# A change to a kernel

A Trainium2 kernel in raw Bass. Each change is traced through the code before it is run; then its result is given, and at the end why.

## The inputs

From the reference program:

~~~python
D_MODEL = 1024
BATCH = 1
SEQ = 256
DEPTH = 2
DEC_BATCH = 1
DEC_SEQ = 32
PAST_LEN = 512
CHUNK = 64
PLE_DIM = 256
MLA_HEADS = 8
NOPE_DIM = 64
ROPE_DIM = 32
V_DIM = 64
Q_LORA = 384
KV_LORA = 256
ROPE_THETA = 10000.0
Q_BLOCK = 128
ATTN_SCALE = (NOPE_DIM + ROPE_DIM) ** -0.5
HG_HEADS = 4
HG_DK = 128
HG_DV = 128
HG_FDIM = HG_HEADS * HG_DK
HG_IDIM = HG_HEADS * HG_DV
HG_BLOCK = 16
N_GROUPS = 4
EXPERTS_PER_GROUP = 8
N_EXPERTS = N_GROUPS * EXPERTS_PER_GROUP
TOP_K = 2
D_EXPERT = 512
MOE_BLOCK = 128
DN_ALPHA = (2 * DEPTH) ** 0.25
DN_BETA = (8 * DEPTH) ** -0.25
EPS = 1e-6
SPLITS = (Q_LORA, KV_LORA, ROPE_DIM, HG_FDIM, HG_FDIM, HG_IDIM, HG_IDIM, D_MODEL, D_MODEL)
D_IN = Q_LORA + KV_LORA + ROPE_DIM + 2 * HG_FDIM + 2 * HG_IDIM + 2 * D_MODEL
kernel_name = 'hybrid_mla_hgrn2_hmoe_stream_step'
~~~

The reference program's inputs, by name, type and shape:

~~~text
x_prompt: float32 [1, 256, 1024]
x_sample: float32 [1, 32, 1024]
p_prompt: float32 [2, 1, 256, 256]
p_sample: float32 [2, 1, 32, 256]
cache_ckv: float32 [2, 1, 512, 256]
cache_krope: float32 [2, 1, 512, 32]
state_hgrn: float32 [2, 1, 4, 128, 128]
ln0_g: float32 [1024]
ln0_b: float32 [1024]
w_in: float32 [2, 1024, 4768]
q_norm: float32 [2, 384]
w_uq: float32 [2, 384, 768]
kv_norm: float32 [2, 256]
w_uk: float32 [2, 256, 8, 64]
w_uv: float32 [2, 256, 8, 64]
hg_lb: float32 [2, 512]
hg_norm: float32 [2, 512]
w_br_a: float32 [2, 512, 1024]
w_br_b: float32 [2, 512, 1024]
w_out: float32 [2, 1024, 1024]
ln1_g: float32 [2, 1024]
ln1_b: float32 [2, 1024]
w_router_group: float32 [2, 1024, 4]
w_router_expert: float32 [2, 1024, 32]
w_e_gate: float32 [2, 32, 1024, 512]
w_e_up: float32 [2, 32, 1024, 512]
w_e_down: float32 [2, 32, 512, 1024]
w_ple: float32 [2, 256, 1024]
w_ple_gate: float32 [2, 1024, 1024]
ln2_g: float32 [2, 1024]
ln2_b: float32 [2, 1024]
~~~

## The kernel

This version passes the check below. Parts that the changes do not touch are left out, as marked.

~~~python
import numpy as np
import concourse.bass as bass
from concourse import mybir
from contextlib import ExitStack
F32 = mybir.dt.float32
I32 = mybir.dt.int32
U32 = mybir.dt.uint32
ALU = mybir.AluOpType
ACT = mybir.ActivationFunctionType
AX = mybir.AxisListType
D = 1024
SEQ, DEC, PAST = 256, 32, 512
DEPTH = 2
# ... lines 14 to 18 left out
EXPERTS, GROUPS, PER_GROUP = 32, 4, 8
# ... lines 20 to 25 left out
P = 128
NT = [128, 128, 32]
T0 = [0, 128, 256]
T = 288
KEYS = PAST + DEC
LEVELS = 7
RING, SLOT = 8, 2048
# ... lines 33 to 35 left out
QUAD, QUADS, CAP = 4, EXPERTS // 4, 32
# ... lines 37 to 40 left out
def constants():
# ... lines 42 to 60 left out
    for i in range(3):
        pos = (np.arange(P) + (T0[i] if i < 2 else PAST)).astype(np.float32)
        ang = pos[:, None] * inv[None, :].astype(np.float32)
        cs, sn = np.cos(ang), np.sin(ang)
        c[:, C_ROPE + 64 * i:C_ROPE + 64 * (i + 1)] = np.concatenate([cs, cs, -sn, sn], 1)
    return c
def mask_rows():
    r = np.zeros((2, 2, SEQ), np.float32)
# ... lines 69 to 72 left out
def chunk_order(a):
    return np.ascontiguousarray(a.reshape(a.shape[:-1] + (P, 8)).swapaxes(-1, -2).reshape(a.shape))
# ... lines 75 to 100 left out
PIECES = weight_pieces()
MOE_PIECES = [(w, h, e) for w in ("eg", "eu", "ed") for h in range(2) for e in range(QUAD)]
LAYER_PIECES = len(PIECES) + QUADS * len(MOE_PIECES)
OFF = dict(cq=(0, 384), kv=(384, 672), f=(672, 1184), q=(1184, 1696), i=(1696, 2208), g=(2208, 2720),
# ... lines 105 to 123 left out
def gated_tensor_jobs():
    out = []
    main, side = 0, 0
    def enter(*jobs):
        nonlocal main
        for job in jobs:
            out.append((job, main % 6))
            main += 1
    def gates(place):
        nonlocal side
        for job in gates_done_at(place):
            out.append((job, 6 + side % 2))
# ... lines 136 to 155 left out
MIX_JOBS = [(("wo", 0, 2), 0), (("wo", 1, 2), 1), (("wo", 0, 0), 2), (("wo", 1, 0), 3), (("t1", 2, 0), 4), (("t1", 2, 1), 5),
            (("rt", 2), 7), (("t1", 0, 0), 0), (("t1", 0, 1), 1), (("wo", 0, 1), 6), (("rt", 0), 3),
            (("rk", 2), 4), (("rk", 0), 5), (("wo", 1, 1), 2), (("t1", 1, 0), 0), (("t1", 1, 1), 1), (("rt", 1), 3),
            (("pl", 0, 2), 2), (("pg", 0, 2), 5), (("rk", 1), 4), (("XT0", 0), 6), (("XT0", 1), 7), (("cnt",), 3)]
MIX_ORDER = [2, 0, 1]
# ... lines 161 to 167 stand in the diff
    tokens = [(("XT", 0), 2), (("XT", 1), 3)] if g < QUADS - 1 else []
    combine = [(job, b) for job, b in zip(COMBINE_JOBS, (7, 0, 1, 2, 3))]
    j = [(("G",), 0)] + plain(0, 1, 2, 3) + ([(("ST0",), 4)] if g == 0 else []) + [(("U",), 1)] + plain(1, 0, 7, 0)
# ... lines 171 to 176 stand in the diff
    if g < QUADS - 1:
        j += [(("ST",), 4)]
    return j
class Book:
    def __init__(self):
# ... lines 182 to 188 left out
        for layer in range(DEPTH):
# ... lines 190 to 193 left out
            for g in range(QUADS):
                for job, b in expert_jobs(g):
                    enter((layer,) + job if job[0] in ("pl", "pg", "ST0") else (layer, "moe", g) + job, b)
# ... lines 197 to 204 left out
        self.eng, self.sem, self.n = eng, sem, 0
    def step(self, ins):
        self.n += 1
        ins.then_inc(self.sem, 1)
        self.eng.wait_ge(self.sem, self.n)
# ... lines 210 to 226 left out
def expert_slots(dense):
# ... lines 228 to 234 left out
    for k in range(QUADS * len(MOE_PIECES)):
        half = first_g + k // QUAD
# ... lines 237 to 239 left out
        out.append(i)
        if i != LNW_SLOT:
            turns.append((half, i))
    return out
def first_released(n):
    layer, k = divmod(n, LAYER_PIECES)
    return len(PIECES) <= k < len(PIECES) + QUAD
def in_blocks(n):
    return BEFORE[n] is not None and first_released(BEFORE[n])
def place_pieces():
    slots, fills, before = [], [], []
    count, last = [0] * SLOTS, [None] * SLOTS
    dense = list(range(RING))
    for layer in range(DEPTH):
        order = [dense[k % RING] for k in range(len(PIECES))]
        order += expert_slots(dense)
        for i in order:
            slots.append(i)
            before.append(last[i])
            count[i] += 2 if last[i] is not None and first_released(last[i]) else 1
            fills.append(count[i])
# ... lines 261 to 263 left out
SLOT_OF, FILLS, BEFORE = place_pieces()
LNW_PIECES = [divmod(SLOT_OF[layer * LAYER_PIECES:].index(LNW_SLOT) - len(PIECES), len(MOE_PIECES)) for layer in range(DEPTH)]
assert all(g == 0 and MOE_PIECES[i][0] == "eu" for g, i in LNW_PIECES)
def spare_slots(layer):
    first = layer * LAYER_PIECES + len(PIECES)
    last = {SLOT_OF[first + k]: divmod(k, len(MOE_PIECES)) for k in range(QUADS * len(MOE_PIECES))}
    out = [i - RING for i, (g, k) in sorted(last.items())
           if RING <= i < RING + ARENA_SLOTS and g == QUADS - 1 and MOE_PIECES[k][0] != "ed"]
    assert len(out) > QUAD
    return out[0:QUAD + 1]
SPARE = [spare_slots(layer) for layer in range(DEPTH)]
# ... lines 275 to 277 left out
def build(nc, x_prompt, x_sample, p_prompt, p_sample, cache_ckv, cache_krope, state_hgrn,
# ... lines 279 to 284 left out
    with ctx:
        def sb(name, cols, dt=F32):
            return ctx.enter_context(nc.sbuf_tensor(name, [P, cols], dt))
        def sem(name):
            return ctx.enter_context(nc.semaphore(name))
# ... lines 290 to 294 left out
        def x_chunks(t, first=0, n=D):
# ... lines 296 to 305 left out
        sm = sb("small", 192)
# ... lines 307 to 309 left out
        def carve(start, *shape):
            n = int(np.prod(shape))
# ... lines 312 to 325 left out
        Y = 4320
        qT = carve(Y, HEADS, 256)
        qTs = carve(Y + 2048, HEADS, 32)
        ckv = carve(Y + 2304, 3, KVL)
        ckvT = carve(Y + 3072, 2, T)
        krp = carve(Y + 3648, 3, QK)
        kT = carve(Y + 3936, HEADS, 256)
        fw = carve(Y + 3936, 3, 512)
        val = carve(Y + 5984, 2, 512)
        qlatT = carve(Y + 5984, 2, 256)
        latT = carve(Y + 6496, 2, 256)
        Z = Y + 7008
# ... lines 338 to 360 left out
        mg = carve(H, 3, D)
# ... lines 362 to 370 left out
        acc = carve(0, 2, D)
        acc2 = carve(2 * D, 2 * P)
# ... lines 373 to 375 left out
        selT = carve(3648, T)
# ... lines 377 to 385 left out
        hidT = carve(6080, 4, 128)
        ye = [hid, eh]
        acc_s = carve(4544, D)
        arena_w = [carve(FIRST_SLOT + i * SLOT, SLOT) for i in range(ARENA_SLOTS)]
        extra_w = [[arena_w[i] for i in SPARE[layer][0:QUAD]] for layer in range(DEPTH)]
        more_homes = [arena_w[SPARE[layer][QUAD]] for layer in range(DEPTH)]
        more_hidT = [home[:, 0:512].rearrange("p (c t) -> p c t", c=4) for home in more_homes]
# ... lines 393 to 402 left out
        suf = cst[:, C_SUF:C_SUF + P]
        tri = cst[:, C_TRI:C_TRI + P]
        ones = cst[:, C_ONE:C_ONE + P]
        iota = cst[:, C_IOTA:C_IOTA + 32]
# ... lines 407 to 413 stand in the diff
        ssk = sm[:, 24:27]
        mx = sm[:, 32:48]
        nb = sm[:, 48:64]
        psum_ = sm[:, 64:80]
        prec = sm[:, 80:96]
        oss = sm[:, 96:108]
        mvs = sm[:, 108:114]
        bend = sm[:, 116:128]
        banks = [ctx.enter_context(nc.psum_tensor(f"bank{b}", [P, 512], F32)) for b in range(BANKS)]
        ring_full = [sem(f"ring_full{i}") for i in range(SLOTS)]
        halves_used = sem("halves_used")
        last_full = sem("last_full")
        block_used = sem("block_used")
        matmuls_done = sem("matmuls_done")
        bank_emptied = [sem(f"bank_emptied{b}") for b in range(BANKS)]
        consts_in = sem("consts_in")
        ident_in = sem("ident_in")
        ln0_in = sem("ln0_in")
        x_in = sem("x_in")
# ... lines 433 to 444 left out
        ln_var = sem("ln_var")
# ... lines 446 to 481 left out
        more_weights = sem("more_weights")
# ... lines 483 to 488 left out
        def job_done(eng, key):
            eng.wait_ge(matmuls_done, book.number(key))
        def job_read(eng, key):
            eng.wait_ge(bank_emptied[book.bank(key)], book.uses(key) + 1)
        def emptied(ins, key):
            return ins.then_inc(bank_emptied[book.bank(key)], 1)
        def bank(key):
            return banks[book.bank(key)]
        def further_passes(eng, layer, turn, body, each_pass=None):
            eng.wait_ge(counts_out, layer + 1)
            fullest = eng.value_load(counts[0:1, 0:1], min_val=0, max_val=T)
            with eng.If(fullest > CAP):
                with eng.Fori(1, MAX_PASS) as k:
                    if each_pass:
                        each_pass()
                    with eng.Fori(0, QUADS) as g:
# ... lines 505 to 518 left out
        def by_chunks(layer):
            return layer < DEPTH - 1
        def sums(layer, t, j):
            if t == 2:
                return acc2[:, P * j:P * j + P]
            return acc[:, t, 512 * j:512 * j + 512]
        def for_sums(layer, t, b):
            return b[:, 0:held(t)]
        def slot(n):
            i = SLOT_OF[n]
            if i < RING:
                return ring[:, i * SLOT:(i + 1) * SLOT]
            if i == LEVEL_SLOT:
                return cst[:, C_LEV:C_LEV + SLOT]
            if i == LB_SLOT:
                return lbr[:, :]
            if i == LNW_SLOT:
                return early
            return xTw[:, 0:SLOT] if i == XT_SLOT else arena_w[i - RING]
# ... lines 538 to 543 left out
        def _(sp):
            def wait_used(n):
                layer, k = divmod(n, LAYER_PIECES)
                if k < len(PIECES):
                    job_done(sp, (layer,) + last_use(PIECES[k]))
# ... lines 549 to 559 stand in the diff
                sp.dma_start(dst, src).then_inc(ring_full[SLOT_OF[n]], 16)
            def await_slot(n):
                layer, k = divmod(n, LAYER_PIECES)
                i = SLOT_OF[n]
                if i >= RING and (BEFORE[n] is None or BEFORE[n] < layer * LAYER_PIECES):
                    if i == LEVEL_SLOT:
                        job_read(sp, (layer, "A", 2, HH - 1, 0))
                    elif i == XT_SLOT:
                        job_done(sp, (layer, "pg", 1, 2))
                    elif i == LNW_SLOT:
                        sp.wait_ge(ln_out, 3 * (2 * layer + 1) + 3)
                    else:
                        job_done(sp, (layer, "mT", 2, 1))
                        sp.wait_ge(stored, 16 * 8 * (layer + 1))
                elif BEFORE[n] is not None:
                    wait_used(BEFORE[n])
            for t in range(3):
                src = x_prompt[0, T0[t]:T0[t] + P, :] if t < 2 else x_sample[0]
                sp.dma_start(x[0:NT[t], t, :], src).then_inc(x_in, 16)
            sp.dma_start(lnw[:, 0, :], ln0_g.partition_broadcast(P)).then_inc(ln0_in, 16)
            sp.dma_start(lnw[:, 1, :], ln0_b.partition_broadcast(P)).then_inc(ln0_in, 16)
            sp.dma_start(ident, consts[:, C_ID:C_ID + P]).then_inc(ident_in, 16)
            for layer in range(DEPTH):
# ... lines 583 to 589 stand in the diff
                    src = experts[w][g * QUAD + e:g * QUAD + e + 1, :, h, :].rearrange("e p n -> p e n")
                    load(layer * LAYER_PIECES + len(PIECES) + k, 1, SLOT, src)
                def load_blocks(ks):
                    for c in range(2):
# ... lines 594 to 600 stand in the diff
                            n = layer * LAYER_PIECES + len(PIECES) + k
                            src = experts[w][g * QUAD + e, :, h, D * c:D * c + D]
                            sp.dma_start(slot(n)[:, D * c:D * c + D], src).then_inc(ring_full[SLOT_OF[n]], 16)
                def load_last(ks):
                    for c in range(2):
                        for k in ks:
                            g, i = divmod(k, len(MOE_PIECES))
                            w, h, e = MOE_PIECES[i]
                            n = layer * LAYER_PIECES + len(PIECES) + k
                            if c == 0:
                                await_slot(n)
                            src = experts[w][g * QUAD + e, :, h, D * c:D * c + D]
                            sp.dma_start(slot(n)[:, D * c:D * c + D], src).then_inc(last_full if c else ring_full[SLOT_OF[n]], 16)
                early_pieces = ARENA_SLOTS + 2
                for key in PIECES:
                    n = piece_number(layer, key)
                    if key == ("pg", 1, 1):
                        for k in range(early_pieces):
                            load_expert(k)
                    name = key[0]
                    if layer and key == ("uq", 0):
                        wait_used(LEVELS_GONE)
                        sp.dma_start(cst_c[:, C_LEV:C_END], consts[:, C_LEV:C_END]).then_inc(consts_in, 16)
                    if n == RING // 2:
                        sp.dma_start(cst_c[:, C_ID + P:C_END], consts[:, C_ID + P:C_END]).then_inc(consts_in, 16)
# ... lines 626 to 628 left out
                    elif name in ("ga", "gb"):
                        a = OFF[name][0] + 512 * key[1]
                        load(n, 4, 512, win[:, 4 * key[2]:4 * key[2] + 4, a:a + 512])
                    elif name == "uq":
                        load(n, 3, 384, w_uq[layer].rearrange("(p c) n -> p c n", c=3)[:, :, 384 * key[1]:384 * key[1] + 384])
                    elif name in ("uk", "uv"):
                        w = w_uk if name == "uk" else w_uv
                        load(n, 2, 512, w[layer].rearrange("(p c) h n -> p c (h n)", c=2))
                    elif name in ("bra", "brb"):
                        w = w_br_a if name == "bra" else w_br_b
                        load(n, 4, 512, w[layer].rearrange("(c p) n -> p c n", p=P)[:, :, 512 * key[1]:512 * key[1] + 512])
                    elif name in ("wo", "pg"):
                        w = w_out if name == "wo" else w_ple_gate
                        v = w[layer].rearrange("(c p) n -> p c n" if name == "wo" else "(p c) n -> p c n", c=8)
                        load(n, 4, 512, v[:, 4 * key[2]:4 * key[2] + 4, 512 * key[1]:512 * key[1] + 512])
                    else:
# ... lines 645 to 656 stand in the diff
            pool.wait_ge(zeroed, 1)
            pool.memset(eps_col, EPS).then_inc(eps_set, 1)
            def load_ln(k, g_row, b_row):
                pool.wait_ge(ln_out, 3 * k)
                pool.dma_start(lnw[:, 0, :], g_row.partition_broadcast(P)).then_inc(lnw_in, 16)
                pool.dma_start(lnw[:, 1, :], b_row.partition_broadcast(P)).then_inc(lnw_in, 16)
            for layer in range(DEPTH):
# ... lines 664 to 675 left out
                for t in range(3):
                    job_read(pool, (layer, "kv", t))
                    dst = ckv_p[layer, 0, T0[t]:T0[t] + P, :] if t < 2 else ckv_s[layer, 0]
                    pool.dma_start(dst, ckv[0:NT[t], t, :]).then_inc(stored, 16)
                    pool.wait_ge(kr_out, 3 * layer + t + 1)
                    dst = krope_p[layer, 0, T0[t]:T0[t] + P, :] if t < 2 else krope_s[layer, 0]
# ... lines 682 to 702 left out
                job_done(pool, (layer, "moe", 0, "U"))
                load_ln(2 + 2 * layer, ln2_g[layer], ln2_b[layer])
                pool.wait_ge(stored, 16 * 8 * (layer + 1))
            for t in range(3):
                pool.wait_ge(ln_out, 3 * 2 * DEPTH + t + 1)
                dst = y_prompt[0, T0[t]:T0[t] + P, :] if t < 2 else y_sample[0]
                pool.dma_start(dst, x[0:NT[t], t, :]).then_inc(stored, 16)
            pool.wait_ge(stored, 16 * (8 * DEPTH + 3))
        @block.tensor
        def _(pe):
            def open_bank(key):
                if book.uses(key):
                    pe.wait_ge(bank_emptied[book.bank(key)], book.uses(key))
                return bank(key)
            def arrived(n):
                pe.wait_ge(ring_full[SLOT_OF[n]], 16 * FILLS[n])
            def done(ins, n=1):
                return ins.then_inc(matmuls_done, n)
            def mm(out, lhsT, rhs, first, last):
                return pe.matmul(out, lhsT, rhs, start=first, stop=last, skip_group_check=True)
            def project(layer, key, tiles, lhs, width, names, blocks=4, turned=None):
                ns = [piece_number(layer, nm) for nm in names]
                for n in ns:
                    arrived(n)
                for t in tiles:
                    b = open_bank((layer,) + key + (t,))
                    k = 0
                    for n in ns:
                        w = slot(n)[:, 0:blocks * width].rearrange("p (c n) -> p c n", c=blocks)
                        for c in range(blocks):
                            if turned and c == 0:
                                job_read(pe, (layer, turned, t, k // blocks))
                            first, last = k == 0, k == blocks * len(ns) - 1
                            tokens = lhs[:, k, T0[t]:T0[t] + NT[t]]
                            for cols, out in cuts(b, t, width):
                                ins = mm(out, tokens, w[:, c, cols], first, last)
                            k += 1
                    done(ins)
            def project_half(layer, key, t, lhs, names, h):
                n = piece_number(layer, names[h])
                arrived(n)
                b = open_bank((layer,) + key + (t,)) if h == 0 else bank((layer,) + key + (t,))
                w = slot(n).rearrange("p (c n) -> p c n", c=4)
                for c in range(4):
                    ins = mm(b[0:NT[t], :], lhs[:, 4 * h + c, T0[t]:T0[t] + NT[t]], w[:, c, :], h + c == 0, h + c == 4)
                if h == 1:
                    done(ins)
            def transposes(layer, key, parts, wait=None):
                b = open_bank((layer,) + key)
                for a, m, src in parts:
                    ins = pe.transpose(b[0:m, a:a + src.shape[0]], src, ident[0:src.shape[0], 0:src.shape[0]])
                done(ins)
# ... lines 755 to 759 left out
            for layer in range(DEPTH):
# ... lines 761 to 1017 left out
                def plain_low(j, t):
                    n = piece_number(layer, ("pl",))
                    arrived(n)
                    w = slot(n).rearrange("p (c n) -> p c n", c=2)
                    b = open_bank((layer, "pl", j, t))
                    for c in range(2):
                        for cols, out in cuts(b, t):
                            ins = mm(out, pT[:, c, T0[t]:T0[t] + NT[t]],
                                     w[:, c, 512 * j + cols.start:512 * j + cols.stop], c == 0, c == 1)
                    done(ins)
# ... lines 1028 to 1036 left out
                def rank(t):
                    pe.wait_ge(route_out, 3 * layer + MIX_ORDER.index(t) + 1)
                    b = open_bank((layer, "rk", t))
                    for k, s in enumerate(MIX_ORDER[0:MIX_ORDER.index(t)]):
                        mm(b[0:NT[t], 0:32], ones[0:NT[s], 0:NT[t]], route[0:NT[s], s, :], k == 0, False)
                    done(mm(b[0:NT[t], 0:32], tri[0:NT[t], 0:NT[t]], route[0:NT[t], t, :], t == MIX_ORDER[0], True))
                def gather_first(tiles):
                    for h in range(2):
                        key = (layer, "XT0", h)
                        b = open_bank(key) if tiles[0] == MIX_ORDER[0] else bank(key)
                        for t in tiles:
                            for c in range(4):
                                k = 4 * h + c
                                ins = mm(b[:, c * P:(c + 1) * P], x[0:NT[t], t, k * P:k * P + P], sel[0:NT[t], t, :],
                                         t == MIX_ORDER[0] and c == 0, t == MIX_ORDER[2])
                        if tiles[-1] == MIX_ORDER[2]:
                            done(ins)
# ... lines 1054 to 1071 left out
                pe.wait_ge(sel_out, QUADS * layer + 1)
                gather_first((1,))
                b = open_bank((layer, "cnt"))
                for t in range(3):
                    ins = mm(b[0:1, 0:32], ones[0:NT[t], 0:1], route[0:NT[t], t, :], t == 0, t == 2)
                done(ins)
                def combine_sample(b, choice=selT, rows=ye):
                    for j in range(2):
                        for e in range(4):
                            ins = mm(b[DEC * e:DEC * e + DEC, P * j:P * j + P], choice[:, T0[2]:T], rows[j][:, P * e:P * e + P], True, True)
                    return ins
                def gather(keys):
                    for h in range(2):
                        b = open_bank(keys[h])
                        for t in range(3):
                            for c in range(4):
                                k = 4 * h + c
                                ins = mm(b[:, c * P:(c + 1) * P], x[0:NT[t], t, k * P:k * P + P], sel[0:NT[t], t, :],
                                         t + c == 0, t == 2)
                        done(ins)
                def transpose_choice(key):
                    b = open_bank(key)
                    for t in range(3):
                        ins = pe.transpose(b[:, T0[t]:T0[t] + NT[t]], selw[0:NT[t], t, :], ident[0:NT[t], 0:NT[t]])
                    done(ins)
                def more(g, n):
                    phase = lambda ins: ins.then_inc(more_matmuls, 1)
                    pe.wait_ge(more_chosen, n + 1)
                    for h in range(2):
                        for c in range(4):
                            k = 4 * h + c
                            for t in range(3):
                                mm(banks[h][:, c * P:(c + 1) * P], x[0:NT[t], t, k * P:k * P + P], sel[0:NT[t], t, :], t == 0, t == 2)
                    for t in range(3):
                        ins = pe.transpose(banks[2][:, T0[t]:T0[t] + NT[t]], selw[0:NT[t], t, :], ident[0:NT[t], 0:NT[t]])
                    phase(ins)
                    pe.wait_ge(more_read, n * 5 + 1)
                    for m in range(2):
                        for h in range(2):
                            pe.wait_ge(more_weights, n * 384 + 64 * (2 * m + h + 1))
                            for c in range(4):
                                for e in range(QUAD):
                                    ins = mm(banks[3 + m][32 * e:32 * e + 32, :], xeT[:, 4 * h + c, 32 * e:32 * e + 32],
                                             extra_w[layer][e][:, c * 512:(c + 1) * 512], h + c == 0, h + c == 4)
                            phase(ins)
                    pe.wait_ge(more_read, n * 5 + 2)
                    for c in range(4):
# ... lines 1119 to 1131 stand in the diff
                        for j in range(2):
                            mm(banks[2 * t + j][:, :], more_selT[layer][:, T0[t]:T0[t] + P], (hid, more_eh[layer])[j], True, True)
                    phase(combine_sample(banks[4], more_selT[layer], (hid, more_eh[layer])))
                    pe.wait_ge(more_read, n * 5 + 5)
                first = layer * LAYER_PIECES + len(PIECES)
                for g in range(QUADS):
                    key = lambda *k: (layer, "moe", g) + k
                    tokens = [key("XT", h) for h in range(2)]
                    def first_layer(name, m):
                        b = open_bank(key(name))
                        for h in range(2):
                            if name == "G":
                                job_read(pe, (layer, "XT0", h) if g == 0 else (layer, "moe", g - 1, "XT", h))
                            ns = [first + len(MOE_PIECES) * g + 8 * m + 4 * h + e for e in range(QUAD)]
                            for n in ns:
                                arrived(n)
                            for c in range(4):
                                for e in range(QUAD):
                                    ins = mm(b[32 * e:32 * e + 32, :], xeT[:, 4 * h + c, 32 * e:32 * e + 32],
                                             slot(ns[e])[:, c * 512:(c + 1) * 512], h + c == 0, h + c == 4)
                                if name == "G" and g == 0 and h == 0 and c == 1:
                                    ins.then_inc(block_used, 1)
                            if h == 0:
                                ins.then_inc(halves_used, 1)
                        done(ins)
                    first_layer("G", 0)
                    if g == 0:
                        plain(0, 1)
                        pe.wait_ge(selw_out, QUADS * layer + 1)
                        transpose_choice((layer, "ST0"))
                    first_layer("U", 1)
                    if g == 0:
                        plain(1, 0)
                    elif g < QUADS - 1:
                        pe.wait_ge(sel_out, QUADS * layer + 2 + g)
                        gather(tokens)
                    job_read(pe, key("U"))
                    b = open_bank(key("hT"))
                    for c in range(4):
                        ins = pe.transpose(b[:, c * P:(c + 1) * P], hid[:, c:DE:4], ident)
                    done(ins)
                    job_read(pe, key("hT"))
                    if g == QUADS - 1:
                        for job in COMBINE_JOBS + [("Y", 0), ("Y", 1), ("XT", 0), ("XT", 1)]:
# ... lines 1176 to 1208 stand in the diff
                        gather(tokens)
                    if g < QUADS - 1:
                        pe.wait_ge(selw_out, QUADS * layer + 2 + g)
                        transpose_choice(key("ST"))
        @block.scalar
        def _(act):
# ... lines 1215 to 1219 left out
            def layer_norm(k, tiles=range(3)):
                for t in tiles:
                    act.wait_ge(ln_var, ln_place(k, t))
                    n = NT[t]
                    rstd(ln_rs[0:n, t:t + 1], mvs[0:n, 2 * t + 1:2 * t + 2], 1.0, n, ln_rstd)
            def read_x(key_name, layer, t, halves):
                for h in halves:
# ... lines 1227 to 1229 left out
                    emptied(act.copy(xT[:, 4 * h:4 * h + 4, T0[t]:T0[t] + NT[t]], src), key)
            def norm_and_turn(k, layer, behind_first=None):
                for t in range(3):
                    layer_norm(k, (t,))
                    if layer < DEPTH:
# ... lines 1235 to 1244 left out
            for layer in range(DEPTH):
# ... lines 1246 to 1291 left out
                def early_gate(name, j, t):
                    key, w = (layer, name, j, t), held(t)
                    job_done(act, key)
                    emptied(act.copy(dict(ga=gate_a, gb=gate_b)[name][j][t][:, 0:w], bank(key)[:, 0:w]), key)
# ... lines 1296 to 1300 left out
                for t in range(3):
# ... lines 1302 to 1304 left out
                    emptied(act.copy(ckvT[:, :, T0[t]:T0[t] + NT[t]], src), key)
# ... lines 1306 to 1378 left out
                emptied(act.copy(aT[:, :, T0[2]:T], bank(key)[:, 0:128].rearrange("p (c t) -> p c t", c=4)), key)
# ... lines 1380 to 1396 left out
                for t in range(3):
# ... lines 1398 to 1426 left out
                    emptied(act.copy(oT[:, :, T0[t]:T0[t] + n], bank(key)[:, :].rearrange("p (h t) -> p h t", h=HH)[:, :, 0:n]), key)
                for name, j, t in GATE_ORDER:
                    z = dict(ga=gate_a, gb=gate_b)[name][j][t][:, 0:held(t)]
# ... lines 1430 to 1441 left out
                for t in MIX_ORDER:
                    n = NT[t]
                    act.wait_ge(route_e, 3 * layer + MIX_ORDER.index(t) + 1)
# ... lines 1445 to 1448 left out
                def read_tokens(key):
                    job_done(act, key)
                    emptied(act.copy(xeT[:, 0:4, :], bank(key)[:, :].rearrange("p (c t) -> p c t", c=4)), key)
                def read_choice(key):
# ... lines 1453 to 1459 stand in the diff
                        for e in range(QUAD):
                            src = experts[r // 2][bass.ds(g * QUAD + e, 1), :, r % 2, :].rearrange("e p n -> p (e n)")
                            act.dma_start(extra_w[layer][e], src).then_inc(more_weights, 16)
                        if r == 2:
                            act.activation(more_eh[layer], banks[3][:, :], ACT.Silu).then_inc(more_gated, 1)
                for g in range(QUADS):
                    key = (layer, "moe", g, "G")
# ... lines 1467 to 1472 left out
                    elif g < QUADS - 1:
                        read_tokens((layer, "moe", g, "XT", 0))
                    key = (layer, "moe", g, "hT")
                    job_done(act, key)
                    emptied(act.copy(hidT[:, :, :], bank(key)[:, :].rearrange("p (c t) -> p c t", c=4)), key)
                    if g == QUADS - 1:
                        further_passes(act, layer, turn, more)
                        logs_and_exps()
                    key = (layer, "moe", g, "Y", 0)
                    job_done(act, key)
                    emptied(act.copy(ye[0], bank(key)[:, :]), key)
                    if g == 0:
# ... lines 1485 to 1487 left out
                        read_tokens((layer, "moe", g, "XT", 0))
                    if g < QUADS - 1:
                        read_choice((layer, "moe", g, "ST"))
# ... lines 1491 to 1496 left out
                    ins.then_inc(sample_moved, 1)
                norm_and_turn(2 + 2 * layer, layer + 1, move_sample)
        @block.vector
        def _(dve):
# ... lines 1501 to 1514 stand in the diff
                parts = [slice(0, 512), slice(512, 1024)] if first_half else [slice(0, 1024)]
                for cols in parts:
                    ins = dve.scalar_tensor_tensor(src[0:n, cols], src[0:n, cols], mvs[0:n, 2 * t:2 * t + 1], lnw[0:n, 0, cols],
                                                   ALU.subtract, ALU.mult)
# ... lines 1519 to 1526 left out
            def read_x(key_name, layer, dst, tiles=range(3)):
                for t in tiles:
# ... lines 1529 to 1532 left out
                    emptied(dve.tensor_copy(dst[:, 4:8, T0[t]:T0[t] + n], src), key)
# ... lines 1534 to 1549 left out
            for layer in range(DEPTH):
# ... lines 1551 to 1599 left out
                for t in range(3):
# ... lines 1601 to 1604 left out
                    dve.tensor_copy(cqT[:, :, T0[t]:T0[t] + n], b[:, 0:384].rearrange("p (c t) -> p c t", c=3)[:, :, 0:n])
                    if t < 2:
                        ins = dve.tensor_copy(kT[NOPE:QK, :, T0[t]:T0[t] + P], bcast(b[NOPE:QK, 384:512], 1, HEADS))
# ... lines 1608 to 1740 left out
                def gate_ready(name, j, t):
                    dve.wait_ge(early_gates, 12 * layer + GATE_ORDER.index((name, j, t)) + 1)
# ... lines 1743 to 1797 left out
                def choose_tile(t, ranks):
                    n = NT[t]
                    s4 = sel[0:n, t, :].rearrange("p (e s) -> p e s", e=QUAD)
                    return dve.tensor_tensor(s4, bcast(places[0:n, :], 1, QUAD), bcast(ranks, 2, CAP), ALU.is_equal)
                def place_tile(t):
                    key = (layer, "rk", t)
                    job_done(dve, key)
                    ins = choose_tile(t, bank(key)[0:NT[t], 0:QUAD])
# ... lines 1806 to 1825 left out
                def choose(first):
                    for t in range(3):
                        ins = choose_tile(t, posm[0:NT[t], t, first])
                    return ins
                def weigh(first):
                    for t in range(3):
                        n = NT[t]
                        s4 = sel[0:n, t, :].rearrange("p (e s) -> p e s", e=QUAD)
                        w4 = selw[0:n, t, :].rearrange("p (e s) -> p e s", e=QUAD)
                        ins = dve.tensor_tensor(w4, s4, bcast(wsel[0:n, t, first], 2, CAP), ALU.mult)
# ... lines 1836 to 1840 left out
                for t in range(3):
# ... lines 1842 to 1844 left out
                    dve.wait_ge(route_v, 3 * layer + MIX_ORDER.index(t) + 1)
# ... lines 1846 to 1852 left out
                dve.wait_ge(sel_out, QUADS * layer + 1)
                weigh(slice(0, QUAD)).then_inc(selw_out, 1)
                key = (layer, "cnt")
                job_done(dve, key)
                step(dve.reduce_max(rsm[0:1, 0, 1:9], bank(key)[0:1, 0:32].rearrange("p (q e) -> p q e", e=QUAD), AX.X))
# ... lines 1858 to 1872 left out
                def add_job(g, job):
                    key = (layer, "moe", g) + job
                    a, src = acc2, bank(key)[:, 0:2 * P]
                    if job[1] < 2:
# ... lines 1877 to 1887 stand in the diff
                        ins = dve.tensor_scalar(posm[0:NT[t], t, :], posm[0:NT[t], t, :], float(-CAP), None, ALU.add)
                    dve.drain()
                def more(g, n):
                    choose(bass.ds(g * QUAD, QUAD))
                    dve.drain()
                    weigh(bass.ds(g * QUAD, QUAD)).then_inc(more_chosen, 1)
                    dve.wait_ge(more_matmuls, n * 9 + 2)
                    for h in range(2):
                        dve.tensor_copy(xeT[:, 4 * h:4 * h + 4, :], banks[h][:, :].rearrange("p (c t) -> p c t", c=4))
                    dve.tensor_copy(more_selT[layer][:, 0:T], banks[2][:, 0:T]).then_inc(more_read, 1)
                    dve.wait_ge(more_gated, n + 1)
                    dve.wait_ge(more_matmuls, n * 9 + 6)
                    dve.tensor_tensor(hid[:, :], more_eh[layer], banks[4][:, :], ALU.mult).then_inc(more_read, 1)
                    dve.wait_ge(more_matmuls, n * 9 + 7)
                    dve.tensor_copy(more_hidT[layer][:, :, :], banks[5][:, :].rearrange("p (c t) -> p c t", c=4)).then_inc(more_read, 1)
                    dve.wait_ge(more_matmuls, n * 9 + 9)
                    dve.tensor_copy(hid[:, :], banks[6][:, :])
                    dve.tensor_copy(more_eh[layer], banks[7][:, :]).then_inc(more_read, 1)
                    dve.wait_ge(more_matmuls, n * 9 + 10)
                    for t in range(2):
                        for j in range(2):
                            a = sums(layer, t, j)
                            dve.tensor_tensor(a, a, for_sums(layer, t, banks[2 * t + j]), ALU.add)
                    a = acc2
                    dve.tensor_tensor(a, a, banks[4][:, 0:2 * P], ALU.add).then_inc(more_read, 1)
                    dve.wait_ge(more_read, n * 5 + 5)
                gated(0, 2)
                for g in range(QUADS):
                    job_done(dve, (layer, "moe", g, "G"))
                    if g < QUADS - 1:
                        quad = slice((g + 1) * QUAD, (g + 2) * QUAD)
                        choose(quad).then_inc(sel_out, 1)
# ... lines 1920 to 1922 left out
                        dve.wait_ge(sel_out, QUADS * layer + g + 2)
                        weigh(quad).then_inc(selw_out, 1)
                    job_read(dve, (layer, "moe", g, "G"))
                    key = (layer, "moe", g, "U")
# ... lines 1927 to 1929 left out
                        gated(1, 0)
                    elif g < QUADS - 1:
                        read_tokens((layer, "moe", g, "XT", 1))
                    if g == QUADS - 1:
# ... lines 1934 to 1939 stand in the diff
                    if g == 0:
                        gated(0, 0)
                        gated(1, 1)
                        gated(1, 2)
                        for j in range(2):
                            job_read(dve, (layer, "pl", j, 2))
                    if g < QUADS - 1:
                        for job in COMBINE_JOBS:
                            add_job(g, job)
                    else:
                        add_and_norm(0)
                        add_job(g, ("C", 2))
                        job_read(dve, (layer, "moe", g, "C", 2))
                        dve.sem_inc(sums_ready, 1)
                        add_and_norm(1)
                    if g == 0:
                        read_tokens((layer, "moe", g, "XT", 1))
# ... lines 1957 to 1963 left out
_NAMES = ['x_prompt', 'x_sample', 'p_prompt', 'p_sample', 'cache_ckv', 'cache_krope', 'state_hgrn', 'ln0_g', 'ln0_b',
          'w_in', 'q_norm', 'w_uq', 'kv_norm', 'w_uk', 'w_uv', 'hg_lb', 'hg_norm', 'w_br_a', 'w_br_b', 'w_out',
          'ln1_g', 'ln1_b', 'w_router_group', 'w_router_expert', 'w_e_gate', 'w_e_up', 'w_e_down', 'w_ple',
          'w_ple_gate', 'ln2_g', 'ln2_b']
_OUTS = [(1, SEQ, D), (1, DEC, D), (DEPTH, 1, SEQ, KVL), (DEPTH, 1, SEQ, ROPE), (DEPTH, 1, HH, DK, DK),
         (DEPTH, 1, DEC, KVL), (DEPTH, 1, DEC, ROPE), (DEPTH, 1, HH, DK, DK)]
def kernel(**inputs):
# ... lines 1971 to 1973 left out
    arrays = {f"in_{n}": np.ascontiguousarray(inputs[n]) for n in _NAMES}
    for n in ("x_prompt", "x_sample", "ln0_g", "ln0_b", "ln1_g", "ln1_b", "w_out"):
        arrays[f"in_{n}"] = chunk_order(arrays[f"in_{n}"])
    for n in ("ln2_g", "ln2_b", "w_ple", "w_ple_gate", "w_e_down"):
        rows = arrays[f"in_{n}"]
        arrays[f"in_{n}"] = np.concatenate([chunk_order(rows[:-1]), rows[-1:]])
    for n in ("p_prompt", "p_sample"):
# ... lines 1981 to 1986 stand in the diff
    arrays["in_w_uk_turned"] = np.ascontiguousarray(arrays["in_w_uk"].reshape(DEPTH, P, 2, HEADS, NOPE).transpose(0, 4, 3, 2, 1))
    args = [nc.dram_tensor(n, a.shape, mybir.dt.from_np(a.dtype), kind="ExternalInput").ap() for n, a in arrays.items()]
    args += [nc.dram_tensor(f"out_{i}", s, F32, kind="ExternalOutput").ap() for i, s in enumerate(_OUTS)]
    build(nc, *args)
    r = run_bass_kernel_spmd(nc, [arrays], core_ids=[0])
    return tuple(r.results[0][f"out_{i}"] for i in range(len(_OUTS)))
~~~

## The check

Each version is built for the chip and then run in the instruction-level simulator with its race detector on. The run must end, and the outputs must be finite and agree with the reference within bounds. A version can fail by a data race, a semaphore race, a deadlock, NaN or inf, wrong values, a read of memory that it has not written, or a refusal by the build. The simulator fills memory that was never written with NaN and refuses most reads of bytes that still belong to an earlier tile. The race detector takes semaphore waits and drains, with what follows from them, as order. Queue order serves between TensorE's matmuls and transposes, except in the row-tile case below; on another engine it does not order a compute instruction's write after an earlier compute instruction's read, whatever the distance. It also counts as data races, when nothing orders them, two engines on one PSUM bank and 32-partition quadrant, reads included; two matmuls from different row tiles of one tiling mode into one bank and quadrant; and two Pool instructions in which different Q7 cores both read or both write the same 16 partitions, the cores being counted from each operand's start partition. A wait on an engine's compute instruction covers its earlier compute instructions. Most reads of SBUF or PSUM bytes last written under another tensor's name are refused, padding included.

## Change 1, to the kernel above

~~~diff
--- before.py
+++ after.py
@@ -161,7 +161,7 @@
 BANKS = 8
 JOBS = tensor_jobs()
 GATED_JOBS = gated_tensor_jobs()
-COMBINE_JOBS = [("C", t, j) for t in range(2) for j in range(2)] + [("C", 2)]
+COMBINE_JOBS = [("C", t, j) for j in range(2) for t in range(2)] + [("C", 2)]
 def expert_jobs(g):
     def plain(j, t, b, c):
         return [(("pl", j, t), b), (("pg", j, t), c)] if g == 0 else []
@@ -171,6 +171,8 @@
     if g:
         j += tokens
     j += [(("hT",), 4)]
+    if g == QUADS - 1:
+        return j + [(("Y", 0), 5)] + combine[0:2] + [(("Y", 1), 6)] + combine[2:]
     j += [(("Y", 0), 5), (("Y", 1), 6)] + plain(0, 0, 7, 0) + plain(1, 1, 1, 2) + plain(1, 2, 3, 4) + combine
     if not g:
         j += tokens
@@ -407,7 +409,7 @@
         places = sm[:, 128:160]
         eps_col = sm[:, 0:1]
         ssq = sm[:, 1:4]
-        ln_st = sm[:, 4:16]
+        ln_st = [sm[:, 4:16], sm[:, 160:172], sm[:, 4:16]]
         ln_mv = sm[:, 16:18]
         ln_rs = sm[:, 18:21]
         ln_nm = sm[:, 21:24]
@@ -549,11 +551,13 @@
                     return
                 quad, i = divmod(k - len(PIECES), len(MOE_PIECES))
                 w, h, _ = MOE_PIECES[i]
-                if h == 0:
-                    order = ("eg", "eu", "ed").index(w) + 1
-                    sp.wait_ge(halves_used, 3 * (QUADS * layer + quad) + order)
+                if w == "ed":
+                    job_done(sp, (layer, "moe", quad, "Y", h))
+                elif h == 0:
+                    order = ("eg", "eu").index(w) + 1
+                    sp.wait_ge(halves_used, 2 * (QUADS * layer + quad) + order)
                 else:
-                    job_done(sp, (layer, "moe", quad) + dict(eg=("G",), eu=("U",), ed=("Y", 1))[w])
+                    job_done(sp, (layer, "moe", quad) + dict(eg=("G",), eu=("U",))[w])
             def load(n, c, cols, src):
                 await_slot(n)
                 dst = slot(n)[:, 0:c * cols].rearrange("p (c n) -> p c n", c=c)
@@ -583,7 +587,7 @@
                 win = w_in[layer].rearrange("(p c) n -> p c n", c=8)
                 experts = dict(eg=w_e_gate[layer].rearrange("e (p h c) n -> e p h (c n)", p=P, h=2),
                                eu=w_e_up[layer].rearrange("e (p h c) n -> e p h (c n)", p=P, h=2),
-                               ed=w_e_down[layer].rearrange("e (p h c) n -> e p h (c n)", p=P, h=2))
+                               ed=w_e_down[layer].rearrange("e p j c n -> e p j (c n)"))
                 def load_expert(k):
                     g, i = divmod(k, len(MOE_PIECES))
                     w, h, e = MOE_PIECES[i]
@@ -594,7 +598,7 @@
                         if c == 0:
                             sp.wait_ge(block_used, layer + 1)
                         else:
-                            sp.wait_ge(halves_used, 3 * QUADS * layer + 1)
+                            sp.wait_ge(halves_used, 2 * QUADS * layer + 1)
                         for k in ks:
                             g, i = divmod(k, len(MOE_PIECES))
                             w, h, e = MOE_PIECES[i]
@@ -645,12 +649,14 @@
                         load(n, 2, D, w_ple[layer].rearrange("(p c) n -> p c n", c=2))
                 ks = [k for k in range(QUADS * len(MOE_PIECES)) if in_blocks(layer * LAYER_PIECES + len(PIECES) + k)]
                 assert ks == list(range(ks[0], ks[0] + QUAD)) and ks[0] >= early_pieces
-                for k in range(early_pieces, QUADS * len(MOE_PIECES) - QUAD):
+                for k in range(early_pieces, QUADS * len(MOE_PIECES) - 2 * QUAD):
                     if k == ks[0]:
                         load_blocks(ks)
                     if k not in ks:
                         load_expert(k)
-                load_last(range(QUADS * len(MOE_PIECES) - QUAD, QUADS * len(MOE_PIECES)))
+                for j in range(2):
+                    k = QUADS * len(MOE_PIECES) - QUAD * (2 - j)
+                    load_last(range(k, k + QUAD))
         @block.gpsimd
         def _(pool):
             pool.memset(sm[:, :], 0.0).then_inc(zeroed, 1)
@@ -1119,13 +1125,12 @@
                         ins = pe.transpose(banks[5][:, c * P:(c + 1) * P], hid[:, c:DE:4], ident)
                     phase(ins)
                     pe.wait_ge(more_read, n * 5 + 3)
-                    for h in range(2):
-                        pe.wait_ge(more_weights, n * 384 + 64 * (4 + h + 1))
-                        for c in range(2):
-                            for j in range(2):
-                                for e in range(QUAD):
-                                    ins = mm(banks[6 + j][32 * e:32 * e + 32, :], more_hidT[layer][:, 2 * h + c, 32 * e:32 * e + 32],
-                                             extra_w[layer][e][:, c * D + 512 * j:c * D + 512 * j + 512], h + c == 0, h + c == 2)
+                    for j in range(2):
+                        pe.wait_ge(more_weights, n * 384 + 64 * (4 + j + 1))
+                        for c in range(4):
+                            for e in range(QUAD):
+                                ins = mm(banks[6 + j][32 * e:32 * e + 32, :], more_hidT[layer][:, c, 32 * e:32 * e + 32],
+                                         extra_w[layer][e][:, c * 512:c * 512 + 512], c == 0, c == 3)
                         phase(ins)
                     pe.wait_ge(more_read, n * 5 + 4)
                     for t in range(2):
@@ -1176,33 +1181,35 @@
                             job_read(pe, (layer, "moe", g - 1) + job)
                         job_read(pe, key("G"))
                         further_passes(pe, layer, turn, more)
-                    ys = [open_bank(key("Y", j)) for j in range(2)]
-                    for h in range(2):
-                        ns = [first + len(MOE_PIECES) * g + 16 + 4 * h + e for e in range(QUAD)]
+                    def last_layer(j):
+                        b = open_bank(key("Y", j))
+                        ns = [first + len(MOE_PIECES) * g + 16 + 4 * j + e for e in range(QUAD)]
                         for n in ns:
                             arrived(n)
-                        for c in range(2):
-                            if g == QUADS - 1 and h == 1 and c == 1:
-                                pe.wait_ge(last_full, 16 * QUAD * (layer + 1))
-                            for j in range(2):
-                                for e in range(QUAD):
-                                    ins = mm(ys[j][32 * e:32 * e + 32, :], hidT[:, 2 * h + c, 32 * e:32 * e + 32],
-                                             slot(ns[e])[:, c * D + 512 * j:c * D + 512 * j + 512], h + c == 0, h + c == 2)
-                                if h == 1 and c == 1:
-                                    done(ins)
-                        if h == 0:
-                            ins.then_inc(halves_used, 1)
+                        for c in range(4):
+                            if g == QUADS - 1 and c == 2:
+                                pe.wait_ge(last_full, 16 * QUAD * (2 * layer + j + 1))
+                            for e in range(QUAD):
+                                ins = mm(b[32 * e:32 * e + 32, :], hidT[:, c, 32 * e:32 * e + 32],
+                                         slot(ns[e])[:, c * 512:c * 512 + 512], c == 0, c == 3)
+                        done(ins)
+                    def combine(j):
+                        job_read(pe, key("Y", j))
+                        for t in range(2):
+                            b = open_bank(key("C", t, j))
+                            done(mm(b[:, :], selT[:, T0[t]:T0[t] + P], ye[j], True, True))
+                    last_layer(0)
+                    if g < QUADS - 1:
+                        last_layer(1)
                     if g == 0:
                         plain(0, 0)
                         plain(1, 1)
                         plain(1, 2)
                     job_read(pe, (layer, "ST0") if g == 0 else (layer, "moe", g - 1, "ST"))
-                    for k in (("Y", 0), ("Y", 1)):
-                        job_read(pe, key(*k))
-                    for t in range(2):
-                        for j in range(2):
-                            b = open_bank(key("C", t, j))
-                            done(mm(b[:, :], selT[:, T0[t]:T0[t] + P], ye[j], True, True))
+                    combine(0)
+                    if g == QUADS - 1:
+                        last_layer(1)
+                    combine(1)
                     done(combine_sample(open_bank(key("C", 2))))
                     if g == 0:
                         pe.wait_ge(sel_out, QUADS * layer + 2 + g)
@@ -1453,7 +1460,8 @@
                     job_done(act, key)
                     emptied(act.copy(selT[:, 0:T], bank(key)[:, 0:T]), key)
                 read_tokens((layer, "XT0", 0))
-                experts = [w[layer].rearrange("e (p h c) n -> e p h (c n)", p=P, h=2) for w in (w_e_gate, w_e_up, w_e_down)]
+                experts = [w[layer].rearrange("e (p h c) n -> e p h (c n)", p=P, h=2) for w in (w_e_gate, w_e_up)]
+                experts.append(w_e_down[layer].rearrange("e p j c n -> e p j (c n)"))
                 def more(g, n):
                     for r in range(6):
                         act.wait_ge(more_matmuls, n * 9 + 1 + (0, 2, 3, 4, 5, 7)[r])
@@ -1501,14 +1509,14 @@
             steps = Steps(dve, vec_step)
             step = steps.step
             def half_stats(t, src, h):
-                return dve.bn_stats(ln_st[0:NT[t], 6 * h:6 * h + 6], src[0:NT[t], 512 * h:512 * h + 512])
+                return dve.bn_stats(ln_st[t][0:NT[t], 6 * h:6 * h + 6], src[0:NT[t], 512 * h:512 * h + 512])
             def layer_norm(k, t, src, first_half=None):
                 half_stats(t, src, 0)
                 step(half_stats(t, src, 1))
                 normalize(k, t, src, first_half)
             def normalize(k, t, src, first_half=None):
                 n, at = NT[t], ln_place(k, t)
-                dve.bn_aggr(mvs[0:n, 2 * t:2 * t + 2], ln_st[0:n, :]).then_inc(ln_var, 1)
+                dve.bn_aggr(mvs[0:n, 2 * t:2 * t + 2], ln_st[t][0:n, :]).then_inc(ln_var, 1)
                 if at == 3 * k + 1:
                     dve.wait_ge(*((lnw_in, 32 * k) if k else (ln0_in, 32)))
                 dve.wait_ge(ln_var, at)
@@ -1877,11 +1885,12 @@
                         a, src = sums(layer, job[1], job[2]), for_sums(layer, job[1], bank(key))
                     job_done(dve, key)
                     emptied(dve.tensor_tensor(a, a, src, ALU.add), key)
+                def add_last(t, j):
+                    add_job(QUADS - 1, ("C", t, j))
+                    job_read(dve, (layer, "moe", QUADS - 1, "C", t, j))
+                    step(half_stats(t, acc[:, t, :], j))
                 def add_and_norm(t):
-                    for j in range(2):
-                        add_job(QUADS - 1, ("C", t, j))
-                        job_read(dve, (layer, "moe", QUADS - 1, "C", t, j))
-                        step(half_stats(t, acc[:, t, :], j))
+                    add_last(t, 1)
                     normalize(2 + 2 * layer, t, acc[:, t, :], None if t else x_half)
                 def next_pass():
                     for t in range(3):
@@ -1934,6 +1943,8 @@
                         for job in COMBINE_JOBS:
                             job_read(dve, (layer, "moe", g - 1) + job)
                         further_passes(dve, layer, turn, more, next_pass)
+                        for t in range(2):
+                            add_last(t, 0)
                     key = (layer, "moe", g, "Y", 1)
                     job_done(dve, key)
                     emptied(dve.tensor_copy(ye[1], bank(key)[:, :]), key)
@@ -1981,6 +1992,8 @@
         rows = arrays[f"in_{n}"]
         arrays[f"in_{n}"] = np.ascontiguousarray(rows.reshape(DEPTH, rows.shape[2], P, 2).transpose(0, 2, 3, 1))
     arrays["in_cache_krope"] = np.ascontiguousarray(arrays["in_cache_krope"][:, 0].swapaxes(-1, -2))
+    down = arrays["in_w_e_down"].reshape(DEPTH, EXPERTS, P, 4, 2, 512)
+    arrays["in_w_e_down"] = np.ascontiguousarray(down.transpose(0, 1, 2, 4, 3, 5))
     arrays["in_consts"] = constants()
     arrays["in_masks"] = mask_rows()
     arrays["in_cache_turned"] = np.ascontiguousarray(arrays["in_cache_ckv"].reshape(DEPTH, PAST, P, 2).transpose(0, 2, 3, 1))
~~~

### Trace

1. The diff in order:
   - `COMBINE_JOBS` becomes j-major: C00, C10, C01, C11, C2.
   - `expert_jobs` for the last group: Y0 bank 5, two C, Y1 bank 6, the rest.
   - `ln_st` becomes three views of `sm`: columns 4:16, 160:172, 4:16.
   - `wait_used`: `halves_used` falls from 3 to 2 per group; ed pieces wait on job Y h.
   - `experts["ed"]`: p, j, (c n). `load_blocks`: threshold `2 * QUADS * layer + 1`.
   - The load loop stops 8 pieces early; `load_last` is called twice, both times incrementing `last_full`.
   - PE `more` and PE last layer: one output half j at a time, `slot` columns c*512; `last_full` is waited on per j.
   - ACT `more` uses the new ed layout. DVE: `ln_st[t]`, `add_last`, and two `add_last(t, 0)` before Y1.
   - Host: `in_w_e_down` is transposed.

2. Does the job book match PE's issue order? For g = 7, the list after hT is Y0/5, C00/7, C10/0, Y1/6, C01/1, C11/2, C2/3. PE issues `last_layer(0)`, `combine(0)`, `last_layer(1)`, `combine(1)`, then `combine_sample`. These agree. For g = 1..6 it is Y0, Y1, C00, C10, C01, C11, C2, then ST after the combines; PE does the same. For g = 0 the three plain pairs stand between Y1 and the combines in both.

3. Does `halves_used` still count right? Only `first_layer` increments it, once for G and once for U, when `h == 0`. Group q of layer L reaches 2*(8L+q)+1 at G and +2 at U. SP waits on exactly those, and `load_blocks` on 16L+1. No ed increment remains and no ed wait uses it. Closed by `job_done(sp, (layer, "moe", quad, "Y", h))`, since piece 16+4j+e is read only in Y j.

4. Weight layout: the host array goes from [.., P, 4, 2, 512] to [.., P, 2, 4, 512], so piece j holds c-major blocks of 512 columns. PE reads `slot(ns[e])[:, c * 512:c * 512 + 512]` with `hidT[:, c]`, c = 0..3, start at c = 0, stop at c = 3. The contraction row is p*4+c, matching `hid[:, c:DE:4]`. The half-loads of `load_last` cover columns 0:1024 (c = 0, 1) and 1024:2048 (c = 2, 3); PE waits at `c == 2`. The columns line up.

5. `more`: ACT's r = 4 and r = 5 load j = 0 and 1, PE waits for 64*5 and 64*6 past n*384. ACT issues r = 5 only after `more_matmuls` has reached n*9+8, which is the phase of j = 0. The phase count per pass is 1 + 4 + 1 + 2 + 1 = 9, unchanged. Each `more_weights` batch is issued only after PE has consumed the previous one, so that shared semaphore is never fed by two batches at once.

6. DVE statistics: at the last group the order is t0 half 0, t1 half 0, then t0 half 1, aggregate, t1 half 1, aggregate. A common buffer would lose t0's half; 4:16 and 160:172 are apart. Column 172 is below 192 and `places` ends at 160. The later t = 2 write to 4:16 follows t0's `bn_aggr`, whose `ln_var` increment DVE awaits. Whether another name covers 160:172 lies in left-out lines. Each `add_last` waits with `job_read` on its own add before `half_stats`, and steps afterwards.

7. Can the last group lock up? DVE needs C00 and C10 before it copies Y1. PE gives those after Y0 is read by ACT, before `last_layer(1)`. ACT copies Y0 without needing Y1. PE then issues Y1, DVE copies it, and PE goes on. `ye[0]` is read by C00 and C10 only after `job_read` of Y0; `ye[1]` only after that of Y1. No cycle there.

8. `last_full`. With QUADS = 8 there are 192 pieces. The calls are `load_last(range(184, 188))` and `load_last(range(188, 192))`. In each, c = 0 increments the slot's `ring_full`, c = 1 gives four DMAs of +16 on `last_full`. So layer 0 collects 64 from j = 0 and 64 from j = 1. PE waits at Y0 for 16*4*(0+0+1) = 64 and at Y1 for 128; in layer 1 for 192 and 256. Before the change the sole wait per layer was for the complete total of four DMAs.

9. Question: can increments of pieces 188..191 meet the wait for 64 meant for 184..187? SP's issue order is c = 1 of 184..187, c = 0 of 188..191 (each behind `await_slot`), c = 1 of 188..191. SP has no wait on `last_full` or on the completion of the first four. The only possible order is through `await_slot(n)`, which waits for the earlier occupant of the slot. To imply that the first four landed, it would have to wait on Y0 of group 7, because PE first awaits `last_full` there.

10. Which occupant is that? `expert_slots` is partly left out. Y0 of group 7 uses pieces 184..187, so 188..191 would have to reuse those very slots. But Y1's pieces are requested while at least 8 ring slots and, by `assert len(out) > QUAD`, more than 4 arena slots exist. The in-place half-load of `load_last` is also meant to run ahead of use. In addition, `ns` of G and U in group 7 alone take 16 pieces whose release comes before Y0. An occupant from those or earlier is waited for through `halves_used`, G or U, all before PE's first `last_full` wait. Nothing then orders the j = 0 second halves before the j = 1 second halves are in flight.

11. Consequence: the Trainium skill's DMA page says that completion is not FIFO per issuing engine, and that with two DMAs in flight on one semaphore an intermediate threshold can be met by the later one's engine increments. Here 64 can be made up of, say, 48 plus fragments from pieces 184..187 and the rest from 188..191. PE would then read columns 1024:2048 of a slot whose data has not all landed. The final thresholds 128 and 256 are totals and sound; 64 and 192 are not. `ring_full` at c = 0 covers only the first half. The suspicion therefore stands.

12. Weighing: steps 2 to 7 leave no certain failure. The fault of step 8 is present in every run on the default path, in layer 0's last group, as a wait that different increments can meet; a data race on the slot's second half is its companion. The forecast is a semaphore race on `last_full`. The remaining doubt is the hidden slot turn order, which could make the batches wait for each other.

Verdict before the run: it fails with a semaphore race (chance of passing: 13 in 100).

### Result

The version failed with a semaphore race.

~~~text
SemaphoreRace: PE (I-4525) waits for semaphore $123 last_full >= 64, which can be met by SP (I-514) (incremented it to 16), SP (I-515) (incremented it to 32), SP (I-516) (incremented it to 48), SP (I-517) (incremented it to 64) and also by SP (I-526) (incremented it to 80), SP (I-527) (incremented it to 96), SP (I-528) (incremented it to 112), SP (I-529) (incremented it to 128): on hardware the wait may pass after either.
~~~

## Trying a fix

Steps 8 to 11 found it: PE's wait (I-4525) for `last_full >= 64` belongs to layer 0's Y0; SP's I-514 to I-517 load its second halves, I-526 to I-529 those of Y1. Each half needs its own semaphore, counted per layer.

~~~diff
--- before.py
+++ after.py
@@ -425,5 +425,5 @@
         ring_full = [sem(f"ring_full{i}") for i in range(SLOTS)]
         halves_used = sem("halves_used")
-        last_full = sem("last_full")
+        last_full = [sem(f"last_full{j}") for j in range(2)]
         block_used = sem("block_used")
         matmuls_done = sem("matmuls_done")
@@ -606,5 +606,5 @@
                             src = experts[w][g * QUAD + e, :, h, D * c:D * c + D]
                             sp.dma_start(slot(n)[:, D * c:D * c + D], src).then_inc(ring_full[SLOT_OF[n]], 16)
-                def load_last(ks):
+                def load_last(ks, full):
                     for c in range(2):
                         for k in ks:
@@ -615,5 +615,5 @@
                                 await_slot(n)
                             src = experts[w][g * QUAD + e, :, h, D * c:D * c + D]
-                            sp.dma_start(slot(n)[:, D * c:D * c + D], src).then_inc(last_full if c else ring_full[SLOT_OF[n]], 16)
+                            sp.dma_start(slot(n)[:, D * c:D * c + D], src).then_inc(full if c else ring_full[SLOT_OF[n]], 16)
                 early_pieces = ARENA_SLOTS + 2
                 for key in PIECES:
@@ -657,5 +657,5 @@
                 for j in range(2):
                     k = QUADS * len(MOE_PIECES) - QUAD * (2 - j)
-                    load_last(range(k, k + QUAD))
+                    load_last(range(k, k + QUAD), last_full[j])
         @block.gpsimd
         def _(pool):
@@ -1189,5 +1189,5 @@
                         for c in range(4):
                             if g == QUADS - 1 and c == 2:
-                                pe.wait_ge(last_full, 16 * QUAD * (2 * layer + j + 1))
+                                pe.wait_ge(last_full[j], 16 * QUAD * (layer + 1))
                             for e in range(QUAD):
                                 ins = mm(b[32 * e:32 * e + 32, :], hidT[:, c, 32 * e:32 * e + 32],
~~~

Each semaphore gains exactly 64 per layer, so its waits for 64 and 128 are complete totals. Layer 1's increments follow slot waits on layer 1 jobs, which PE reaches after layer 0's waits. One more semaphore is used, likely inside the 256 on the core, of which some are reserved. The remaining risk is a fault that the first one hid, chiefly another use of columns 160:172 of `sm` in left-out lines. Chance of passing: 87 in 100.

The patched version passed the check.

The pass confirms that separate counts remove the race, and the hunks passed together. It is a cure that adds no wait and keeps the split; it gives up only one more semaphore. "Each half needs its own semaphore" is too strong: on the one semaphore, an SP wait for the first batch (`last_full >= 64` in layer 0) before the second batch is issued would order them too. The slot waits that already stand between the batches do not, because they do not imply that the first batch has landed. That layer 1's increments "follow slot waits on layer 1 jobs" can be read in `place_pieces` and `await_slot`: in layer 1, each of `PIECES` after the first `RING` waits for the layer 1 job that used its slot last, and SP issues the last pieces after those waits. The patched version was not run on a chip.

## Why change 1 failed

Batches of DMAs that can be in flight together and are waited for separately need separate semaphores, or the later batch must be ordered after the completion of the first or after the wait for it. The rule follows from the Trainium skill's DMA page: engines finish independently. Before the change, one batch per layer and a wait for `16 * QUAD * (layer + 1)`, the total issued so far, protected these lines. A chip could multiply with weight bytes in columns 1024:2048 that have not landed.

The trace in hindsight. The forecast before the run was right; steps 8, 9 and 11 decided it. Step 10 rests on left-out lines of `expert_slots` and on a guess about slot turns; the message settles that doubt, since the checker found no order that keeps the second batch from filling the count. Step 10's list of waits is also incomplete: an earlier group's `ed` occupant is waited for with its own Y job, not with `halves_used`, G or U; the conclusion does not change. Step 8 says "Before the change the sole wait per layer was for the complete total of four DMAs"; for layer 1 the value was 16*4*2 = 128, the total of eight over both layers. In the patched version the check finds no fault in the loop order, the weight layout, the `ln_st` columns or the `halves_used` counts.

To carry over. When two batches of DMAs share a semaphore, as when a change splits one batch in two, check whether each wait is for the total of everything that can be in flight on it; if a wait is for a partial total, look for a wait on the issuing queue that holds the later batch back until the first has landed or that wait has passed.
